# A change to a kernel

A Trainium2 kernel in Tile. Each change is traced through the code before it is run; then its result is given, and at the end why.

## The inputs

From the reference program:

~~~python
D_MODEL = 1024
BATCH = 1
SEQ = 2048
DEPTH = 1
D_MIX = 2 * D_MODEL
M_WIDTH = D_MIX // 2
M_HEADS = 4
M_HD = M_WIDTH // M_HEADS
M_CHUNK = 64
CONV_K = 4
A_WIDTH = D_MIX - M_WIDTH
A_HEADS = 8
A_VHD = A_WIDTH // A_HEADS
A_QKD = A_VHD // 2
Q_BLOCK = 128
N_BUCKETS = 32
MAX_DIST = 128
EPS = 1e-6
SPLIT_SIZES = (M_WIDTH, M_WIDTH, M_WIDTH, M_WIDTH, M_WIDTH, M_HEADS, M_HEADS,
               A_WIDTH, A_WIDTH, A_WIDTH, A_WIDTH)
D_IN = 5 * M_WIDTH + 2 * M_HEADS + 4 * A_WIDTH
kernel_name = "hymba_mlstm_diffattn_hybrid"
_drawn_inputs = setup_inputs
def setup_inputs(seed: int = 0) -> dict:
    key = jax.random.key(seed)
    ks = jax.random.split(key, 20)
    f32 = jnp.float32
    nrm = lambda k, s: jax.random.normal(k, s, f32)
    return {
        "x": nrm(ks[0], (BATCH, SEQ, D_MODEL)),
        "c": nrm(ks[1], (BATCH, D_MODEL)),
        "norm_w": 1.0 + 0.02 * nrm(ks[2], (DEPTH, D_MODEL)),
        "w_ada": 0.3 * D_MODEL ** -0.5 * nrm(ks[3], (DEPTH, D_MODEL, 3 * D_MODEL)),
        "b_ada": 0.01 * nrm(ks[4], (DEPTH, 3 * D_MODEL)),
        "w_in": D_MODEL ** -0.5 * nrm(ks[5], (DEPTH, D_MODEL, D_IN)),
        "b_i": 0.1 * nrm(ks[6], (DEPTH, M_HEADS)),
        "b_f": jnp.linspace(3.0, 6.0, M_HEADS, dtype=f32)[None, :] + 0.1 * nrm(ks[7], (DEPTH, M_HEADS)),
        "conv_q_w": CONV_K ** -0.5 * nrm(ks[8], (DEPTH, CONV_K, M_WIDTH)),
        "conv_k_w": CONV_K ** -0.5 * nrm(ks[9], (DEPTH, CONV_K, M_WIDTH)),
        "m_norm_w": 1.0 + 0.02 * nrm(ks[10], (DEPTH, M_WIDTH)),
        "lambda_q1": 0.1 * nrm(ks[11], (DEPTH, A_QKD)),
        "lambda_k1": 0.1 * nrm(ks[12], (DEPTH, A_QKD)),
        "lambda_q2": 0.1 * nrm(ks[13], (DEPTH, A_QKD)),
        "lambda_k2": 0.1 * nrm(ks[14], (DEPTH, A_QKD)),
        "a_norm_w": 1.0 + 0.02 * nrm(ks[15], (DEPTH, A_VHD)),
        "rel_bias": 0.5 * nrm(ks[16], (N_BUCKETS, A_HEADS)),
        "w_out": D_MIX ** -0.5 * nrm(ks[17], (DEPTH, D_MIX, D_MODEL)),
        "final_norm_w": 1.0 + 0.02 * nrm(ks[18], (D_MODEL,)),
    }
def setup_inputs(seed=0):
    import zlib
    import numpy as np
    out = dict(_drawn_inputs(seed))
    spreads = {}
    factors = {'norm_w': 8.0,
     'b_ada': 8.0,
     'b_i': 200.0,
     'b_f': 2.739,
     'conv_q_w': 4.28,
     'conv_k_w': 4.174,
     'm_norm_w': 150.683,
     'lambda_q1': 6.966,
     'lambda_k1': 8.0,
     'lambda_q2': 8.0,
     'lambda_k2': 8.0,
     'a_norm_w': 120.134,
     'rel_bias': 5.043,
     'final_norm_w': 25.344}
    for name, (base, spread) in spreads.items():
        noise = np.random.default_rng([zlib.crc32(name.encode()), seed]).standard_normal(out[name].shape)
        drawn = base * np.exp(spread * noise) if base else spread * noise
        out[name] = __import__('jax').numpy.asarray(drawn.astype(out[name].dtype))
    for name, factor in factors.items():
        out[name] = (out[name] * factor).astype(out[name].dtype)
    return out
~~~

## The kernel

This version passes the check below. Parts that the changes do not touch are left out, as marked.

~~~python
import heapq
import numpy as np
import concourse.bass as bass
import concourse.tile as tile
from concourse import mybir
F32 = mybir.dt.float32
F32R = mybir.dt.float32r
AF = mybir.ActivationFunctionType
ALU = mybir.AluOpType
AX = mybir.AxisListType
PSUM = bass.MemoryType.PSUM
DRAM = bass.MemoryType.DRAM
P = 128
S = 2048
D = 1024
NT = S // P
KT = D // P
MH = 4
MD = 256
AH = 8
EPS = 1e-6
BIG = 1e30
C_MQ, C_MK, C_MV, C_MO, C_MZ, C_MI = 0, 1024, 2048, 3072, 4096, 5120
C_AQ = 5128
C_AK, C_AV, C_AZ = C_AQ + 1024, C_AQ + 2048, C_AQ + 3072
def bucket_table():
# ... lines 27 to 30 left out
    b = np.where(n < 16, n, large)
    t = np.zeros((33, 384), np.float32)
    for xx in range(383):
        nn = 255 - xx
        if nn >= 0:
            t[b[nn], xx] = 1.0
        else:
            t[32, xx] = 1.0
    t[32, 383] = 1.0
    return t
NR = 36864
NF = 14888
ATT = 16384
W0 = 28672
MST = 8192
SML = 10272
RAW = 11296
TMP = 13344
def shaped(a, shape):
    if len(shape) == 2:
        return a.rearrange("p (a b) -> p a b", a=shape[0])
    if len(shape) == 3:
        return a.rearrange("p (a b c) -> p a b c", a=shape[0], b=shape[1])
    return a
class Lane:
    def __init__(self, prog, name):
        self.prog, self.name = prog, name
    def __getattr__(self, method):
        def note(*args, **kwargs):
            self.prog.note(self.name, method, args, kwargs)
        return note
class Program:
    LANES = ("tensor", "vector", "scalar", "gpsimd", "sync")
    CELL = {"SB": 32, "PSUM": 512, "DRAM": 512}
    SELF = {"tensor": 0.0, "vector": 130.0, "scalar": 150.0, "gpsimd": 130.0, "sync": 0.0}
    CROSS = {"tensor": 420.0, "vector": 180.0, "scalar": 200.0, "gpsimd": 180.0, "sync": 100.0}
    def __init__(self):
        self.ops = []
        self.wrote, self.read = {}, {}
        self.hold = None
        for n in self.LANES:
            setattr(self, n, Lane(self, n))
# ... lines 73 to 100 left out
    def width(ap):
        n = 1
        for d in ap.shape[1:]:
            n *= d
        return n
# ... lines 106 to 156 left out
        ops = self.ops
# ... lines 158 to 203 left out
    def issue(self, nc):
        for k in self.order():
            lane, method, args, kwargs = self.ops[k][:4]
            getattr(getattr(nc, lane), method)(*args, **kwargs)
class K:
    def __init__(self, tc, ins, out):
        self.tc = tc
        self.nc = Program()
        self.i = ins
        self.out = out
    def r(self, off, shape):
        return shaped(self.ar[:, off:off + int(np.prod(shape))], shape)
    def f(self, off, shape, dt=F32, parts=P):
        a = self.af[0:parts, off:off + int(np.prod(shape))]
        return shaped(a if dt is F32 else a.bitcast(dt), shape)
    def split(self, hi, lo, src, scale=1.0, lo_eng=None):
        nc = self.nc
        nc.scalar.activation(hi, src, AF.Copy, scale=scale)
        hf = hi.bitcast(F32)
        if scale == 1.0:
            (lo_eng or nc.vector).tensor_tensor(lo, src, hf, op=ALU.subtract)
        else:
            nc.vector.scalar_tensor_tensor(lo, src, scale, hf, op0=ALU.mult, op1=ALU.subtract)
    def build(self):
        tc, nc = self.tc, self.nc
        with tc.tile_pool(name="cst", bufs=1) as cst, \
             tc.tile_pool(name="ps", bufs=1, space=PSUM) as ps, \
             tc.tile_pool(name="dr", bufs=1, space=DRAM) as dr, \
# ... lines 232 to 234 left out
            self.ar = cst.tile([P, NR], F32R, name="ar")
            self.af = cst.tile([P, NF], F32, name="af")
            self.banks()
            self.constants()
            self.columns()
            self.load_x(0)
            for g in range(4):
                self.adaln(g)
                at = len(nc.ops) - 1
                self.make_h(0, (2 * g, 2 * g + 1))
            nc.hold = at
            self.load_x(1)
            self.make_h(1)
            self.spill_h(0)
            self.spill_h(1)
            self.phase_a(0)
            self.gate_rows(0)
            self.late_constants()
            self.bias_tiles()
            self.out_gate()
            self.load_x(2)
            self.load_x(3)
            self.make_h(2)
            self.make_h(3)
            self.spill_h(2)
            self.spill_h(3)
            self.attention(0)
            self.phase_a(1)
            self.gate_rows(1)
            self.gates()
            self.attention(1)
            self.phase_m(0)
            self.phase_m(1)
            self.mlstm()
            self.out_proj()
            nc.issue(tc.nc)
    def scratch(self):
        dr = self.dr
        def d(name, shape):
            return dr.tile(shape, F32, name=name)
        self.dQ = [d(f"dQ{h}", [2, P, S]) for h in range(AH)]
# ... lines 276 to 282 left out
        self.dG = [d(f"dG{t}", [P, 8, 512]) for t in range(4)]
        self.dH = [d(f"dH{t}", [2, P, KT, 512]) for t in range(4)]
        self.dC = [d(f"dC{t}", [P, 8, 512]) for t in range(4)]
        self.dB = d("dB", [P, D])
        self.dT = [d(f"dT{h}", [P * 513]) for h in range(AH)]
        self.dM = d("dM", [64, P])
    def banks(self):
        ps = self.ps
        self.ring = {
            "S": [ps.tile([P, 1024], F32, name=f"ps_S{j}") for j in range(2)],
            "tr": [ps.tile([P, 512], F32, name="ps_tr")],
            "pv": [ps.tile([P, 512], F32, name="ps_pv")],
            "pj": [ps.tile([P, 512], F32, name=f"ps_pj{j}") for j in range(2)],
        }
        self.ring["mm"] = [t[:, j * 512:(j + 1) * 512] for t in self.ring["S"] for j in range(2)]
        self.ring["hh"] = self.ring["mm"] + self.ring["tr"] + self.ring["pv"]
        self.turn = {t: 0 for t in self.ring}
    def psum(self, tag, name=None):
        r = self.ring[tag]
        self.turn[tag] += 1
        return r[self.turn[tag] % len(r)]
    def constants(self):
        nc, cst = self.nc, self.cst
        from concourse.masks import make_identity
        self.ident = cst.tile([P, P], F32, name="ident")
        make_identity(self.tc.nc, self.ident)
        self.ones = cst.tile([P, P], F32, name="ones")
        nc.gpsimd.memset(self.ones, 1.0)
        self.half = cst.tile([P, 8], F32, name="half")
        nc.gpsimd.memset(self.half, -0.5)
        self.tri = cst.tile([P, P], F32, name="tri")
        nc.gpsimd.affine_select(self.tri, self.ones, pattern=[[1, P]], compare_op=ALU.is_ge,
                                fill=0.0, base=0, channel_multiplier=-1)
        self.hst = cst.tile([P, 3, NT], F32, name="hst")
        self.halo = cst.tile([P, 16, 3], F32, name="halo")
        nc.gpsimd.memset(self.halo, 0.0)
    def late_constants(self):
        nc, cst = self.nc, self.cst
        cw = self.cols[:, 104:168]
        nc.vector.tensor_scalar(cw[:, 0:32], cw[:, 0:32], 1.0 / 64.0, None, op0=ALU.mult)
        self.cw = cw.rearrange("p (j k c) -> p j k c", j=2, k=4)
        self.mnw = self.cols[:, 96:104]
        nc.vector.tensor_scalar(self.mnw, self.mnw, 0.25, None, op0=ALU.mult)
        self.anw = self.cols[:, 168:169]
        nc.vector.tensor_scalar(self.anw, self.anw, 0.4, None, op0=ALU.mult)
        self.bif = cst.tile([P, 8], F32, name="bif")
        nc.sync.dma_start(out=self.bif[:, 0:4], in_=self.i["b_i"][0:1, :].to_broadcast([P, 4]))
        nc.sync.dma_start(out=self.bif[:, 4:8], in_=self.i["b_f"][0:1, :].to_broadcast([P, 4]))
        lq = self.f(MST, [4, 64])
        for j, nm in enumerate(("lambda_q1", "lambda_k1", "lambda_q2", "lambda_k2")):
            nc.sync.dma_start(out=lq[:, j, :], in_=self.i[nm][0:1, :].to_broadcast([P, 64]))
        lt = self.f(MST + 256, [2, 64])
        ls = cst.tile([P, 2], F32, name="ls")
        self.nlam = cst.tile([P, 1], F32, name="nlam")
        for j in range(2):
            nc.vector.tensor_tensor(lt[:, j, :], lq[:, 2 * j, :], lq[:, 2 * j + 1, :], op=ALU.mult)
        nc.vector.tensor_reduce(ls, lt, axis=AX.X, op=ALU.add)
        nc.scalar.activation(ls, ls, AF.Exp)
        nc.vector.tensor_tensor(self.nlam, ls[:, 1:2], ls[:, 0:1], op=ALU.subtract)
        nc.vector.tensor_scalar(self.nlam, self.nlam, -0.2, None, op0=ALU.add)
    def rsqrt(self, dst, src, scale, n, tmp):
        nc = self.nc
        nc.vector.tensor_scalar(tmp, src, scale, EPS, op0=ALU.mult, op1=ALU.add)
        nc.gpsimd.tensor_tensor(dst, tmp, self.half[:, :n], op=ALU.pow)
    def ht(self, slot, lo):
        return self.r(slot * 8192 + lo * 4096, [KT, 512])
    def wring(self, lo):
        return self.r(W0 + lo * 3072, [KT, 3 * P])
    def columns(self):
        nc, cst = self.nc, self.cst
        self.cols = cst.tile([P, 169], F32, name="cols")
        i = self.i
        sets = (((0, i["c"][0]), (32, i["b_ada"][0, 0:2048]), (64, i["norm_w"][0]), (96, i["m_norm_w"][0])),
                ((0, i["conv_q_w"][0].rearrange("k c -> (k c)")), (32, i["conv_k_w"][0].rearrange("k c -> (k c)")),
                 (64, i["a_norm_w"][0])))
        for n, (vecs, parts) in enumerate(zip(sets, (104, 65))):
            rows = self.f(RAW + n * P, [P], parts=parts)
            if n == 0:
                nc.gpsimd.memset(rows, 0.0)
            for at, src in vecs:
                nc.sync.dma_start(out=rows[at:at + src.shape[0] // P, :], in_=src.rearrange("(k p) -> k p", p=P))
            pt = self.psum("pj")
            nc.tensor.transpose(pt[:, 0:parts], rows, self.ident[0:parts, 0:parts])
            nc.vector.tensor_copy(self.cols[:, 104 * n:104 * n + parts], pt[:, 0:parts])
        c8 = self.cols[:, 0:8]
        th = cst.tile([P, KT], F32, name="cth")
        nc.scalar.activation(th, c8, AF.Tanh, scale=0.5)
        self.sc = cst.tile([P, KT], F32, name="sc")
        nc.vector.scalar_tensor_tensor(self.sc, th, 1.0, c8, op0=ALU.add, op1=ALU.mult)
        nc.vector.tensor_scalar(self.sc, self.sc, 0.5, None, op0=ALU.mult)
        self.shift = cst.tile([P, KT], F32, name="shift")
        self.gsc = cst.tile([P, KT], F32, name="gsc")
    def adaln(self, g):
        nc = self.nc
        acc = self.f(SML + 512 * (g % 2), [2, 256])
        for s in range(2):
            slab = self.f((0, 2048, MST)[(2 * g + s) % 3], [4, 2, 256])
            rows = self.i["w_ada"][0, s * 512:(s + 1) * 512, :]
            for q in range(2):
# ... lines 382 to 384 left out
            for j in range(4):
                k = 4 * s + j
                if k == 0:
                    nc.vector.tensor_scalar(acc, slab[:, j], self.sc[:, 0:1], None, op0=ALU.mult)
                else:
                    nc.vector.scalar_tensor_tensor(acc, slab[:, j], self.sc[:, k:k + 1], acc,
                                                   op0=ALU.mult, op1=ALU.add)
        pm = self.psum("pj")
        ks = slice(2 * g, 2 * g + 2)
        for q, dst in ((1, self.gsc), (0, self.shift)):
            for j in range(2):
                nc.tensor.matmul(pm[:, 2 * q + j:2 * q + j + 1], acc[:, q, j * P:(j + 1) * P], self.ones[:, 0:1],
                                 start=True, stop=True)
            nc.vector.tensor_tensor(dst[:, ks], pm[:, 2 * q:2 * q + 2],
                                    self.cols[:, 32 + 8 * q + 2 * g:34 + 8 * q + 2 * g], op=ALU.add)
        nc.vector.scalar_tensor_tensor(self.gsc[:, ks], self.gsc[:, ks], 1.0,
                                       self.cols[:, 64 + 2 * g:66 + 2 * g], op0=ALU.add, op1=ALU.mult)
    def load_x(self, tg):
        nc = self.nc
        x = self.i["x"][0]
        junk = self.f(TMP, [1024]) if tg else self.ring["S"][0]
        ss, tmp, rr = (self.hst[:, q, 4 * tg:4 * tg + 4] for q in range(3))
        for j in range(4):
            t = tg * 4 + j
            xt = self.f(4096 * (1 - tg % 2) + 1024 * j, [1024])
            nc.sync.dma_start(out=xt, in_=x[t * P:(t + 1) * P, :])
            nc.scalar.activation(junk, xt, AF.Square, accum_out=ss[:, j:j + 1])
            self.rsqrt(rr[:, j:j + 1], ss[:, j:j + 1], 1.0 / D, 1, tmp[:, j:j + 1])
            nc.vector.tensor_scalar(xt, xt, rr[:, j:j + 1], None, op0=ALU.mult)
    def make_h(self, tg, ks=range(KT)):
        nc = self.nc
        ybuf = [self.f((TMP if tg == 0 else MST) + 512 * j, [512]) for j in range(3)]
        xt = [self.f(4096 * (1 - tg % 2) + 1024 * j, [1024]) for j in range(4)]
        for k in ks:
            pt = self.psum("hh" if tg == 0 else "pj")
            for j in range(4):
                nc.tensor.transpose(pt[:, j * P:(j + 1) * P], xt[j][:, k * P:(k + 1) * P], self.ident)
            y = ybuf[k % 3]
            nc.scalar.activation(y, pt, AF.Identity, bias=self.shift[:, k:k + 1], scale=self.gsc[:, k:k + 1])
            hi = self.ht(tg % 2, 0)[:, k, :]
            if tg == 0:
                nc.scalar.activation(hi, y, AF.Copy)
            else:
                nc.vector.tensor_copy(hi, y)
            eng = nc.vector if k % 2 and tg else nc.gpsimd
            eng.tensor_tensor(self.ht(tg % 2, 1)[:, k, :], y, hi.bitcast(F32), op=ALU.subtract)
    def spill_h(self, tg):
        for lo in range(2):
            self.nc.sync.dma_start(out=self.dH[tg][lo], in_=self.ht(tg % 2, lo).bitcast(F32))
    def load_h(self, half):
        for tg in (2 * half, 2 * half + 1):
            for lo in range(2):
                self.nc.sync.dma_start(out=self.ht(tg % 2, lo).bitcast(F32), in_=self.dH[tg][lo])
    def out_gate(self):
        nc = self.nc
        ga, gb = self.f(4096, [1024]), self.f(5120, [1024])
        for k in range(KT):
            slab = self.f(6144 + 1024 * (k % 2), [1024])
            nc.sync.dma_start(out=slab, in_=self.i["w_ada"][0, k * P:(k + 1) * P, 2048:3072])
            if k == 0:
                nc.vector.tensor_scalar(ga, slab, self.sc[:, 0:1], None, op0=ALU.mult)
            else:
                nc.vector.scalar_tensor_tensor(ga, slab, self.sc[:, k:k + 1], ga, op0=ALU.mult, op1=ALU.add)
        nc.sync.dma_start(out=gb, in_=self.i["b_ada"][0:1, 2048:3072].to_broadcast([P, 1024]))
        for n in range(2):
            pg = self.psum("pv")
            cs = slice(n * 512, (n + 1) * 512)
            nc.tensor.matmul(pg, self.ones, ga[:, cs], start=True, stop=True)
            nc.vector.tensor_tensor(gb[:, cs], pg, gb[:, cs], op=ALU.add)
        nc.sync.dma_start(out=self.dB, in_=gb)
    def gate_rows(self, half):
        nc, cst = self.nc, self.cst
        G = self.r(34816, [KT, 16])
        if half == 0:
            gw = self.f(TMP + 1024, [KT, 8])
            nc.sync.dma_start(out=gw, in_=self.i["w_in"][0, :, C_MI:C_MI + 8].rearrange("(k p) c -> p k c", p=P))
            nc.vector.tensor_copy(G[:, :, 0:8], gw)
            nc.vector.tensor_tensor(G[:, :, 8:16], gw, G[:, :, 0:8].bitcast(F32), op=ALU.subtract)
            self.pre = cst.tile([P, NT, 8], F32, name="pre")
        gr = self.f(TMP, [1024], parts=16)
        for tg in range(2):
            pg = self.psum("tr")
            n = 0
            for k in range(KT):
                for lo in range(2):
                    nc.tensor.matmul(pg[0:16, :], G[:, k, :], self.ht(tg, lo)[:, k, :],
                                     start=(n == 0), stop=(n == 15))
                    n += 1
            nc.vector.tensor_copy(gr[:, tg * 512:(tg + 1) * 512], pg[0:16, :])
        pt = self.psum("tr")
        ptv = pt[:, 0:128].rearrange("p (c g) -> p c g", g=16)
        for c in range(8):
            nc.tensor.transpose(ptv[:, c, :], gr[:, c * P:(c + 1) * P], self.ident[0:16, 0:16])
        pre = self.pre[:, 8 * half:8 * half + 8, :]
        nc.vector.tensor_copy(pre, ptv[:, :, 8:16])
        nc.vector.tensor_tensor(pre, ptv[:, :, 0:8], pre, op=ALU.add)
    def gates(self):
        nc, cst = self.nc, self.cst
        ao = TMP
        def tmp_(n, parts=P):
            nonlocal ao
            a = self.f(ao, [n], parts=parts)
            ao += n
            return a
        pre = self.pre
        nc.vector.tensor_tensor(pre, pre, self.bif.unsqueeze(1).to_broadcast([P, NT, 8]), op=ALU.add)
        def t64(name):
            return cst.tile([P, 64], F32, name=name)
# ... lines 493 to 520 left out
        bl = cst.tile([64, 1], F32, name="bl")
# ... lines 522 to 534 left out
        nc.vector.tensor_tensor(rows[:, 3, :], rows[:, 0, :], rows[:, 2, :], op=ALU.max)
        p2 = self.psum("tr", "ps_r2")
        nc.tensor.transpose(p2[0:64, 0:1], rows[:, 2, :], self.ident[0:1, 0:1])
        mp = cst.tile([64, 1], F32, name="mp")
        nc.vector.tensor_copy(mp, p2[0:64, 0:1])
        nc.vector.tensor_scalar(cm, cm, mp, None, op0=ALU.max)
        nc.sync.dma_start(out=self.dM, in_=cm)
        p3 = self.psum("pv", "ps_r3")
        nc.tensor.transpose(p3[:, 0:64], cm, self.ident[0:64, 0:64])
        nc.tensor.matmul(p3[:, 64:192], self.ones[0:1, :], rows[:, 2:4, :], start=True, stop=True)
        mall = tmp_(192)
        nc.vector.tensor_copy(mall, p3[:, 0:192])
        self.g_u = u
        self.g_iw, self.g_fl, self.g_ws, self.g_dc = (t64(f"ge{j}") for j in range(4))
        M, mprev, ML = mall[:, 0:64], mall[:, 64:128], mall[:, 128:192]
        nc.vector.tensor_tensor(self.g_iw, mprev, M, op=ALU.subtract)
        nc.vector.tensor_tensor(self.g_fl, b, M, op=ALU.add)
        nc.vector.tensor_tensor(self.g_ws, u, ML, op=ALU.subtract)
        nc.vector.tensor_tensor(self.g_dc, mprev, ML, op=ALU.subtract)
        nc.scalar.activation(self.g_iw, self.g_iw, AF.Exp)
        nc.scalar.activation(self.g_fl, self.g_fl, AF.Exp, scale=-1.0)
        nc.scalar.activation(self.g_ws, self.g_ws, AF.Exp)
        nc.scalar.activation(self.g_dc, self.g_dc, AF.Exp)
    def load_w(self, c0, slot, ncol=P):
        nc = self.nc
        w = self.i["w_in"][0]
        for j in range(ncol // P):
            raw = self.f(RAW + (self.nw % 2) * 1024, [KT, P])
            self.nw += 1
            cs = slice((slot + j) * P, (slot + j + 1) * P)
            hi, lo = self.wring(0)[:, :, cs], self.wring(1)[:, :, cs]
            hold, nc.hold = nc.hold, (nc.hold if self.nw > 2 else None)
            nc.sync.dma_start(out=raw, in_=w[:, c0 + j * P:c0 + (j + 1) * P].rearrange("(k p) c -> p k c", p=P))
            nc.hold = hold
            nc.scalar.activation(hi, raw, AF.Copy)
            nc.gpsimd.tensor_tensor(lo, raw, hi.bitcast(F32), op=ALU.subtract)
        cs = slice(slot * P, slot * P + ncol)
        return self.wring(0)[:, :, cs], self.wring(1)[:, :, cs]
    def proj_c(self, w, slot, name):
        nc = self.nc
        hi, lo = w
        pj = self.psum("pj", name)
        h0, h1 = self.ht(slot, 0), self.ht(slot, 1)
        for k in range(KT):
            nc.tensor.matmul(pj, hi[:, k, :], h0[:, k, :], start=(k == 0), stop=False)
            nc.tensor.matmul(pj, hi[:, k, :], h1[:, k, :], start=False, stop=False)
            nc.tensor.matmul(pj, lo[:, k, :], h0[:, k, :], start=False, stop=(k == KT - 1))
        return pj
    def proj_t(self, w, slot, j2, name):
        nc = self.nc
        hi, lo = w
        pj = self.psum("pj", name)
        h0, h1 = self.ht(slot, 0), self.ht(slot, 1)
        for j in range(2):
            ts = slice((2 * j2 + j) * P, (2 * j2 + j + 1) * P)
            o = pj[:, j * 256:(j + 1) * 256]
            for k in range(KT):
                nc.tensor.matmul(o, h0[:, k, ts], hi[:, k, :], start=(k == 0), stop=False)
                nc.tensor.matmul(o, h0[:, k, ts], lo[:, k, :], start=False, stop=False)
                nc.tensor.matmul(o, h1[:, k, ts], hi[:, k, :], start=False, stop=(k == KT - 1))
        return pj
    def phase_a(self, half):
        nc = self.nc
        if half == 0:
            self.nw, self.wa, self.wc = 0, 0, 2
        tgs = (2 * half, 2 * half + 1)
        st = 0
        def stage():
            nonlocal st
            st += 1
            o = MST + (st % 2) * 1024
            return self.f(o, [512], F32R), self.f(o + 512, [512], F32R)
        def head_qk(c0, slot, dst, scale, nm):
            w = self.load_w(c0, slot)
            for tg in tgs:
                pj = self.proj_c(w, tg % 2, f"ps_a{nm}_{tg}")
                hi, lo = stage()
                self.split(hi, lo, pj, scale)
                ts = slice(tg * 512, (tg + 1) * 512)
                nc.sync.dma_start(out=dst[0][:, ts], in_=hi.bitcast(F32))
                nc.sync.dma_start(out=dst[1][:, ts], in_=lo.bitcast(F32))
        def head_z(h, slot):
            w = self.load_w(C_AZ + P * h, slot)
            for tg in tgs:
                pj = self.proj_c(w, tg % 2, f"ps_az{h}_{tg}")
                hi, lo = stage()
                th, zg = hi.bitcast(F32), lo.bitcast(F32)
                nc.scalar.activation(th, pj, AF.Tanh, scale=0.5)
                nc.vector.scalar_tensor_tensor(zg, th, 1.0, pj, op0=ALU.add, op1=ALU.mult)
                nc.sync.dma_start(out=self.dZ[h][:, tg * 512:(tg + 1) * 512], in_=zg)
        a, c = self.wa, self.wc
        for pr in range(AH // 2):
            h0 = 2 * pr
            head_qk(C_AQ + P * h0, c, self.dQ[h0], -0.125, f"q{h0}")
            head_qk(C_AQ + P * (h0 + 1), a, self.dQ[h0 + 1], -0.125, f"q{h0 + 1}")
            head_qk(C_AK + P * h0, 1, self.dK[h0], 1.0, f"k{h0}")
            head_qk(C_AK + P * (h0 + 1), c, self.dK[h0 + 1], 1.0, f"k{h0 + 1}")
            w = self.load_w(C_AV + 256 * pr, min(a, 1), 256)
            for tg in tgs:
                for j2 in range(2):
                    pj = self.proj_t(w, tg % 2, j2, f"ps_av{pr}_{tg}_{j2}")
                    hi, lo = stage()
                    self.split(hi, lo, pj)
                    t0 = tg * 512 + j2 * 256
                    for s, buf in ((0, hi), (1, lo)):
                        bv = buf.bitcast(F32).rearrange("p (j h e) -> p j h e", j=2, h=2)
                        for hh in range(2):
                            nc.sync.dma_start(
                                out=self.dV[h0 + hh][s][t0:t0 + 256, :].rearrange("(j p) e -> p j e", p=P),
                                in_=bv[:, :, hh, :])
            head_z(h0, c)
            head_z(h0 + 1, 1)
            a, c = c, a
        self.wa, self.wc = a, c
    def bias_tiles(self):
        nc, cst = self.nc, self.cst
        rb = cst.tile([33, AH], F32, name="rb")
        nc.gpsimd.memset(rb, BIG)
        rl = cst.tile([32, AH], F32, name="rl")
        nc.sync.dma_start(out=rb[0:32, :], in_=self.i["rel_bias"])
        nc.sync.dma_start(out=rl, in_=self.i["rel_bias"][31:32, :].to_broadcast([32, AH]))
        nc.vector.tensor_tensor(rb[0:32, :], rl, rb[0:32, :], op=ALU.subtract)
        tb = self.f(SML, [384], parts=33)
        nc.sync.dma_start(out=tb, in_=self.i["bucket_table"])
        lh = self.f(SML + 384, [P], parts=33)
        sb = self.f(SML + 512, [384])
        for h in range(AH):
            nc.vector.tensor_scalar(lh, self.ones[0:33, :], rb[:, h:h + 1], None, op0=ALU.mult)
            pb = self.psum("tr", f"ps_T{h}")
            nc.tensor.matmul(pb[:, 0:384], lh, tb, start=True, stop=True)
            nc.vector.tensor_copy(sb, pb[:, 0:384])
            dst = self.dT[h].rearrange("(p c) -> p c", c=513)[:, 0:384]
            nc.sync.dma_start(out=dst, in_=sb)
    def attention(self, half):
        nc, cst = self.nc, self.cst
        ke_ = S // 2 * (half + 1)
        Kt = self.r(ATT, [2, S])
        Vt = self.r(ATT + 4096, [2, NT, P])
        qbuf = [self.r(ATT + 8192 + 1024 * j, [2, 2, 256]) for j in range(2)]
        wbuf = [(self.r(o, [512]), self.r(o + 512, [512]))
                for o in (ATT + 10240, ATT + 11264, 34944, 35968)[:3]]
        en = ke_
        ebuf = [self.f(en * j, [en]) for j in range(4)]
        T = self.f(SML, [256])
        zt = self.f(SML + 256, [256])
        sqb = self.f(SML + 512, [256])
        dgb = sqb
        c_ = self.f(SML + 768, [256])
        NS = 4
        if half == 0:
            self.nwb = 0
            self.at_small = (
                [cst.tile([P, 4], F32, name=f"mn{j}") for j in range(NS)],
                [cst.tile([P, 1], F32, name=f"nm{j}") for j in range(NS)],
                [cst.tile([P, 2, 2], F32, name=f"Z{j}") for j in range(NS)],
                [cst.tile([P, 2], F32, name=f"rZ{j}") for j in range(NS)],
                [cst.tile([P, 6], F32, name=f"ss{j}") for j in range(2)])
        mnt, nmt, Zt, rt, sst = self.at_small
        ne = 0
        nm_i = 0
        for h in range(AH):
            for m in range(2):
                for s in range(2):
                    nc.sync.dma_start(out=Kt[s * 64:(s + 1) * 64, m, 0:ke_].bitcast(F32),
                                      in_=self.dK[h][s][m * 64:(m + 1) * 64, 0:ke_])
            for s in range(2):
                nc.sync.dma_start(out=Vt[:, s, 0:ke_ // P].bitcast(F32),
                                  in_=self.dV[h][s][0:ke_, :].rearrange("(t p) e -> p t e", p=P))
            nc.sync.dma_start(out=T, in_=self.dT[h][127:127 + P * 512].rearrange("(p c) -> p c", c=512)[:, 0:256])
            for pi in range(4 * half, 4 * half + 4):
                q0 = pi * 256
                Qt = qbuf[pi % 2]
                for m in range(2):
                    for r in range(2):
# ... lines 709 to 713 left out
                for bq in range(2):
# ... lines 715 to 722 left out
                    Z = Zt[sid]
# ... lines 724 to 765 left out
                    w.append(e[0])
                pv = self.psum("pv", f"ps_o{h}_{pi}")
                o = pv[:, 0:256]
                for g in range(pi + 1):
                    last = g == pi
                    tr = self.psum("tr", f"ps_w{h}_{pi}_{g}")
                    blocks = [(2 * g, 0), (2 * g, 1)] + ([] if last else [(2 * g + 1, 0)]) + [(2 * g + 1, 1)]
                    for n, (kb, bq) in enumerate(blocks):
                        nc.tensor.transpose(tr[:, n * P:(n + 1) * P], w[bq][:, kb * P:(kb + 1) * P], self.ident)
                    nn = len(blocks) * P
                    hi, lo = wbuf[self.nwb % 3]
                    self.nwb += 1
                    nc.scalar.activation(hi[:, 0:nn], tr[:, 0:nn], AF.Copy)
                    nc.vector.tensor_tensor(lo[:, 0:nn], tr[:, 0:nn], hi[:, 0:nn].bitcast(F32), op=ALU.subtract)
                    for kk in range(2):
                        kb = 2 * g + kk
                        cs = slice(kk * 256, nn) if kk else slice(0, 256)
                        oo = o[:, 128:256] if (last and kk) else o
                        nc.tensor.matmul(oo, Vt[:, 0, kb, :], hi[:, cs], start=(g == 0 and kk == 0), stop=False)
                        nc.tensor.matmul(oo, Vt[:, 0, kb, :], lo[:, cs], start=False, stop=False)
                        nc.tensor.matmul(oo, Vt[:, 1, kb, :], hi[:, cs], start=False, stop=(last and kk == 1))
                nc.scalar.activation(sqb, o, AF.Square)
                ps = self.psum("tr", f"ps_ss{h}_{pi}")
                for bq in range(2):
                    nc.tensor.matmul(ps[:, bq:bq + 1], sqb[:, bq * P:(bq + 1) * P], self.ones[:, 0:1],
                                     start=True, stop=True)
                s6 = sst[pi % 2]
                self.rsqrt(s6[:, 2:4], ps[:, 0:2], 1.0 / P, 2, s6[:, 0:2])
                for bq in range(2):
                    nc.gpsimd.tensor_scalar(dgb[:, bq * P:(bq + 1) * P], self.ident, s6[:, 2 + bq:3 + bq], 1.0,
                                            op0=ALU.mult, op1=ALU.mult)
                nc.vector.scalar_tensor_tensor(c_, o, self.anw, zt, op0=ALU.mult, op1=ALU.mult)
                nc.tensor.matmul(pv[:, 256:512], self.ones, dgb, start=True, stop=True)
                nc.vector.tensor_tensor(c_, pv[:, 256:512], c_, op=ALU.mult)
                nc.sync.dma_start(out=self.dA[pi // 2][:, h, (pi % 2) * 256:(pi % 2 + 1) * 256], in_=c_)
    def phase_m(self, half):
        nc = self.nc
        bufs = [(self.f(MST + 1040 * j, [515]), self.f(MST + 1040 * j + 516, [512])) for j in range(2)]
        nb = 0
        def stage():
            nonlocal nb
            nb += 1
            return bufs[nb % 2]
        def conv(qk, hm, sub, slot):
            ct = 2 * hm + sub
            dst = self.dMK if qk else self.dMQ
            hl = self.halo[:, qk * 8 + ct, :]
            cw = self.cw[:, qk, :, ct:ct + 1]
            w = self.load_w((C_MK if qk else C_MQ) + P * ct, slot)
            for tg in range(2):
                pj = self.proj_c(w, tg, "")
                xin, acc = stage()
                nc.vector.tensor_copy(xin[:, 0:3], hl)
                nc.scalar.activation(xin[:, 3:515], pj, AF.Copy)
                nc.vector.tensor_copy(hl, xin[:, 512:515])
                nc.vector.tensor_scalar(acc, xin[:, 3:515], cw[:, 3], None, op0=ALU.mult)
                for j in (2, 1, 0):
                    nc.vector.scalar_tensor_tensor(acc, xin[:, j:j + 512], cw[:, j], acc,
                                                   op0=ALU.mult, op1=ALU.add)
                th = xin[:, 0:512]
                nc.scalar.activation(th, acc, AF.Tanh, scale=0.5 if qk else 32.0)
                nc.vector.scalar_tensor_tensor(acc, th, 1.0, acc, op0=ALU.add, op1=ALU.mult)
                nc.sync.dma_start(out=dst[2 * half + tg][:, ct, :], in_=acc)
        def value(hm, slot):
            w = self.load_w(C_MV + 256 * hm, slot, 256)
            for tg in range(2):
                for j2 in range(2):
                    pj = self.proj_t(w, tg, j2, "")
                    out = stage()[1]
                    nc.scalar.activation(out, pj, AF.Copy)
                    nc.sync.dma_start(
                        out=self.dMV[2 * half + tg][j2 * 256:(j2 + 1) * 256, hm, :]
                        .rearrange("(j p) e -> p j e", p=P),
                        in_=out.rearrange("p (j e) -> p j e", j=2))
# ... lines 840 to 865 left out
    def mlstm(self):
        nc, cst = self.nc, self.cst
        o = 0
        def alloc(*shape):
            nonlocal o
            a = self.f(o, list(shape))
            o += int(np.prod(shape))
            return a
# ... lines 874 to 885 left out
        sm = [cst.tile([P, 8, 4], F32, name=f"sm{j}") for j in range(2)]
        bst = cst.tile([P, 4, 6], F32, name="bst")
        mv = cst.tile([P, 4, 2], F32, name="mvt")
        for c in range(NT):
# ... lines 890 to 941 left out
            den = num[:, :, 256]
            nc.vector.tensor_scalar(s[:, 0], den, -1.0, None, op0=ALU.mult)
            nc.vector.tensor_tensor(s[:, 0], den, s[:, 0], op=ALU.max)
            nc.vector.tensor_tensor(s[:, 0], s[:, 0], self.g_fl[:, 4 * c:4 * c + 4], op=ALU.max)
# ... lines 946 to 950 left out
            for h in range(MH):
                nc.vector.tensor_scalar(hn, num[:, h, 0:256], mv[:, h, 0:1], s[:, 6, h:h + 1],
                                        op0=ALU.subtract, op1=ALU.mult)
                pH = self.psum("mm")
                for dt in range(2):
                    nc.tensor.transpose(pH[:, dt * P:(dt + 1) * P], hn[:, dt * P:(dt + 1) * P], self.ident)
                for dt in range(2):
                    j = 2 * h + dt
                    nc.vector.scalar_tensor_tensor(gT[:, j, :], pH[:, dt * P:(dt + 1) * P],
                                                   self.mnw[:, j:j + 1], gT[:, j, :], op0=ALU.mult, op1=ALU.mult)
            nc.sync.dma_start(out=self.dC[g][:, :, cs], in_=gT)
    def out_proj(self):
        nc, cst = self.nc, self.cst
        gb = self.f(6944, [1024])
        stg = [self.f(o, [1024]) for o in (SML, MST, MST + 1024)]
        cat_f = [self.f(MST, [8, P]), self.f(MST + 1024, [8, P])]
        xt = self.f(RAW, [1024])
        fnw = self.f(RAW + 1024, [1024])
        junk = self.f(SML, [1024])
        ch, cl = self.r(32768, [16, P]), self.r(34816, [16, P])
        def wo(k, lo):
            return self.r(((k + 8) % 16) * 2048 + lo * 1024, [1024])
        nc.sync.dma_start(out=gb, in_=self.dB)
        nc.sync.dma_start(out=fnw, in_=self.i["final_norm_w"].rearrange("(o d) -> o d", o=1).to_broadcast([P, 1024]))
        for k in range(16):
            raw = stg[0 if k < 6 else k % 3]
            nc.sync.dma_start(out=raw, in_=self.i["w_out"][0, k * P:(k + 1) * P, :])
            nc.vector.tensor_tensor(raw, raw, gb, op=ALU.mult)
            nc.scalar.activation(wo(k, 0), raw, AF.Copy)
            nc.vector.tensor_tensor(wo(k, 1), raw, wo(k, 0).bitcast(F32), op=ALU.subtract)
        fs = [cst.tile([P, 3], F32, name=f"fs{j}") for j in range(2)]
        for c in range(NT):
            g, cs = c // 4, slice((c % 4) * P, (c % 4 + 1) * P)
            for m, src in ((0, self.dC), (1, self.dA)):
                nc.sync.dma_start(out=cat_f[m], in_=src[g][:, :, cs])
                for q in range(2):
                    fs_, rs = slice(4 * q, 4 * q + 4), slice(8 * m + 4 * q, 8 * m + 4 * q + 4)
                    nc.scalar.activation(ch[:, rs, :], cat_f[m][:, fs_, :], AF.Copy)
                    nc.gpsimd.tensor_tensor(cl[:, rs, :], cat_f[m][:, fs_, :], ch[:, rs, :].bitcast(F32),
                                            op=ALU.subtract)
            nc.sync.dma_start(out=xt, in_=self.i["x"][0, c * P:(c + 1) * P, :])
            for n in range(2):
                ns = slice(n * 512, (n + 1) * 512)
                po = self.psum("pj")
                for k in range(16):
                    nc.tensor.matmul(po, ch[:, k, :], wo(k, 0)[:, ns], start=(k == 0), stop=False)
                    nc.tensor.matmul(po, ch[:, k, :], wo(k, 1)[:, ns], start=False, stop=False)
                    nc.tensor.matmul(po, cl[:, k, :], wo(k, 0)[:, ns], start=False, stop=(k == 15))
                nc.vector.tensor_tensor(xt[:, ns], po, xt[:, ns], op=ALU.add)
            f = fs[c % 2]
            nc.scalar.activation(junk, xt, AF.Square, accum_out=f[:, 0:1])
            self.rsqrt(f[:, 2:3], f[:, 0:1], 1.0 / D, 1, f[:, 1:2])
            nc.vector.scalar_tensor_tensor(xt, xt, f[:, 2:3], fnw, op0=ALU.mult, op1=ALU.mult)
            nc.sync.dma_start(out=self.out[c * P:(c + 1) * P, :], in_=xt)
_INS = ["x", "c", "norm_w", "w_ada", "b_ada", "w_in", "b_i", "b_f", "conv_q_w", "conv_k_w",
        "m_norm_w", "lambda_q1", "lambda_k1", "lambda_q2", "lambda_k2", "a_norm_w",
        "rel_bias", "w_out", "final_norm_w"]
def kernel(**inputs):
# ... lines 1009 to 1014 left out
    for name, a in given.items():
        arrays[f"in_{name}_dram"] = a
        aps[name] = nc.dram_tensor(f"in_{name}_dram", a.shape, mybir.dt.from_np(a.dtype),
                                   kind="ExternalInput").ap()
    out = nc.dram_tensor("out_0_dram", (S, D), F32, kind="ExternalOutput").ap()
# ... lines 1020 to 1024 left out
~~~

## The check

Each version is built for the chip and then run in the instruction-level simulator with its race detector on. The run must end, and the outputs must be finite and agree with the reference within bounds. A version can fail by a data race, a semaphore race, a deadlock, NaN or inf, wrong values, a read of memory that it has not written, or a refusal by the build. The simulator fills memory that was never written with NaN and refuses most reads of bytes that still belong to an earlier tile. Tile gives a tile its slot at its first write; tiles of one tag take their slots in the order in which the code first writes them, while other ready work may be reordered; a deadlock over slots is found when the kernel is built.

## Change 1, to the kernel above

~~~diff
--- before.py
+++ after.py
@@ -40,7 +40,9 @@
     return t
 NR = 36864
 NF = 14888
-ATT = 16384
+HT = (0, 8192, 16384, 0)
+KV = 8192
+ATT = 24576
 W0 = 28672
 MST = 8192
 SML = 10272
@@ -245,21 +247,17 @@
             nc.hold = at
             self.load_x(1)
             self.make_h(1)
-            self.spill_h(0)
-            self.spill_h(1)
-            self.phase_a(0)
-            self.gate_rows(0)
-            self.late_constants()
-            self.bias_tiles()
-            self.out_gate()
-            self.load_x(2)
-            self.load_x(3)
-            self.make_h(2)
+            self.hs = HT[0:2]
+            mid = iter((lambda: (self.late_constants(), self.bias_tiles(), self.spill_h(0), self.spill_h(1)),
+                        lambda: (self.out_gate(), self.gate_rows(0)),
+                        lambda: (self.load_x(2), self.make_h(2), self.load_x(3))))
+            self.phase_a(0, mid)
             self.make_h(3)
+            self.hs = HT[2:4]
+            self.attention(0)
+            self.phase_a(1)
             self.spill_h(2)
             self.spill_h(3)
-            self.attention(0)
-            self.phase_a(1)
             self.gate_rows(1)
             self.gates()
             self.attention(1)
@@ -345,7 +343,7 @@
         nc.vector.tensor_scalar(tmp, src, scale, EPS, op0=ALU.mult, op1=ALU.add)
         nc.gpsimd.tensor_tensor(dst, tmp, self.half[:, :n], op=ALU.pow)
     def ht(self, slot, lo):
-        return self.r(slot * 8192 + lo * 4096, [KT, 512])
+        return self.r(self.hs[slot] + lo * 4096, [KT, 512])
     def wring(self, lo):
         return self.r(W0 + lo * 3072, [KT, 3 * P])
     def columns(self):
@@ -406,31 +404,31 @@
         ss, tmp, rr = (self.hst[:, q, 4 * tg:4 * tg + 4] for q in range(3))
         for j in range(4):
             t = tg * 4 + j
-            xt = self.f(4096 * (1 - tg % 2) + 1024 * j, [1024])
+            xt = self.f((0 if tg == 1 else 4096) + 1024 * j, [1024])
             nc.sync.dma_start(out=xt, in_=x[t * P:(t + 1) * P, :])
             nc.scalar.activation(junk, xt, AF.Square, accum_out=ss[:, j:j + 1])
             self.rsqrt(rr[:, j:j + 1], ss[:, j:j + 1], 1.0 / D, 1, tmp[:, j:j + 1])
             nc.vector.tensor_scalar(xt, xt, rr[:, j:j + 1], None, op0=ALU.mult)
     def make_h(self, tg, ks=range(KT)):
         nc = self.nc
-        ybuf = [self.f((TMP if tg == 0 else MST) + 512 * j, [512]) for j in range(3)]
-        xt = [self.f(4096 * (1 - tg % 2) + 1024 * j, [1024]) for j in range(4)]
+        ybuf = [self.f((TMP if tg == 0 else 0) + 512 * j, [512]) for j in range(3)]
+        xt = [self.f((0 if tg == 1 else 4096) + 1024 * j, [1024]) for j in range(4)]
         for k in ks:
-            pt = self.psum("hh" if tg == 0 else "pj")
+            pt = self.psum("hh")
             for j in range(4):
                 nc.tensor.transpose(pt[:, j * P:(j + 1) * P], xt[j][:, k * P:(k + 1) * P], self.ident)
             y = ybuf[k % 3]
             nc.scalar.activation(y, pt, AF.Identity, bias=self.shift[:, k:k + 1], scale=self.gsc[:, k:k + 1])
-            hi = self.ht(tg % 2, 0)[:, k, :]
-            if tg == 0:
+            hi, lo = (self.r(HT[tg] + 4096 * j, [KT, 512])[:, k, :] for j in range(2))
+            if tg == 0 and k < 6:
                 nc.scalar.activation(hi, y, AF.Copy)
             else:
                 nc.vector.tensor_copy(hi, y)
-            eng = nc.vector if k % 2 and tg else nc.gpsimd
-            eng.tensor_tensor(self.ht(tg % 2, 1)[:, k, :], y, hi.bitcast(F32), op=ALU.subtract)
+            eng = nc.vector if k % 2 and (tg or k > 5) else nc.gpsimd
+            eng.tensor_tensor(lo, y, hi.bitcast(F32), op=ALU.subtract)
     def spill_h(self, tg):
         for lo in range(2):
-            self.nc.sync.dma_start(out=self.dH[tg][lo], in_=self.ht(tg % 2, lo).bitcast(F32))
+            self.nc.sync.dma_start(out=self.dH[tg][lo], in_=self.r(HT[tg] + 4096 * lo, [KT, 512]).bitcast(F32))
     def load_h(self, half):
         for tg in (2 * half, 2 * half + 1):
             for lo in range(2):
@@ -563,7 +561,7 @@
             self.nw += 1
             cs = slice((slot + j) * P, (slot + j + 1) * P)
             hi, lo = self.wring(0)[:, :, cs], self.wring(1)[:, :, cs]
-            hold, nc.hold = nc.hold, (nc.hold if self.nw > 2 else None)
+            hold, nc.hold = nc.hold, None
             nc.sync.dma_start(out=raw, in_=w[:, c0 + j * P:c0 + (j + 1) * P].rearrange("(k p) c -> p k c", p=P))
             nc.hold = hold
             nc.scalar.activation(hi, raw, AF.Copy)
@@ -593,7 +591,7 @@
                 nc.tensor.matmul(o, h0[:, k, ts], lo[:, k, :], start=False, stop=False)
                 nc.tensor.matmul(o, h1[:, k, ts], hi[:, k, :], start=False, stop=(k == KT - 1))
         return pj
-    def phase_a(self, half):
+    def phase_a(self, half, mid=iter(())):
         nc = self.nc
         if half == 0:
             self.nw, self.wa, self.wc = 0, 0, 2
@@ -645,6 +643,9 @@
             head_z(h0, c)
             head_z(h0 + 1, 1)
             a, c = c, a
+            for step in mid:
+                step()
+                break
         self.wa, self.wc = a, c
     def bias_tiles(self):
         nc, cst = self.nc, self.cst
@@ -668,11 +669,11 @@
     def attention(self, half):
         nc, cst = self.nc, self.cst
         ke_ = S // 2 * (half + 1)
-        Kt = self.r(ATT, [2, S])
-        Vt = self.r(ATT + 4096, [2, NT, P])
-        qbuf = [self.r(ATT + 8192 + 1024 * j, [2, 2, 256]) for j in range(2)]
+        Kt = self.r(KV, [2, S])
+        Vt = self.r(KV + 4096, [2, NT, P])
+        qbuf = [self.r(ATT + 1024 * j, [2, 2, 256]) for j in range(2)]
         wbuf = [(self.r(o, [512]), self.r(o + 512, [512]))
-                for o in (ATT + 10240, ATT + 11264, 34944, 35968)[:3]]
+                for o in (ATT + 2048, ATT + 3072, 34944)]
         en = ke_
         ebuf = [self.f(en * j, [en]) for j in range(4)]
         T = self.f(SML, [256])
@@ -969,7 +970,7 @@
         junk = self.f(SML, [1024])
         ch, cl = self.r(32768, [16, P]), self.r(34816, [16, P])
         def wo(k, lo):
-            return self.r(((k + 8) % 16) * 2048 + lo * 1024, [1024])
+            return self.r((4, 5, 6, 7, 12, 13, 0, 1, 2, 3, 8, 9, 10, 11, 14, 15)[k] * 2048 + lo * 1024, [1024])
         nc.sync.dma_start(out=gb, in_=self.dB)
         nc.sync.dma_start(out=fnw, in_=self.i["final_norm_w"].rearrange("(o d) -> o d", o=1).to_broadcast([P, 1024]))
         for k in range(16):
~~~

### Trace

1. The hunks in order.
   - Constants: `HT = (0, 8192, 16384, 0)`, `KV = 8192`, and `ATT` moves from 16384 to 24576, all columns of `ar`.
   - `build`: the h work, gate rows, bias tiles and out gate move into `mid` callbacks inside `phase_a(0)`. `make_h(3)` follows it, and the spills of h2 and h3 follow `phase_a(1)`.
   - `ht` reads through `self.hs`.
   - `load_x`: the x tiles lie at column 0 of `af` for group 1 and at 4096 otherwise.
   - `make_h`: `ybuf` moves from `MST` to column 0 for every group but 0. The PSUM ring is now always "hh", the h bases come from `HT`, and some engine choices change.
   - `spill_h` uses `HT[tg]`.
   - `load_w` always clears the hold.
   - `phase_a` takes `mid` and runs one step per head pair.
   - `attention`: new K/V offsets; the Q and `wbuf` offsets are rewritten for the new `ATT` and give the same columns as before.
   - `out_proj`: `wo` uses a new slot permutation.

2. `ar` map. h0 takes 0..8192, h1 8192..16384, h2 16384..24576 and h3 0..8192. `Kt` is [2, 2048] at 8192..12288 and `Vt` is [2,16,128] at 12288..16384. `qbuf` covers 24576..26624. `wbuf` covers 26624..27648, 27648..28672 and 34944..35968. The weight ring is 28672..34816 and `G` is 34816..34944. All of it is below NR = 36864, and no two regions live at the same time overlap.

3. Is `self.hs` set before `ht` first reads it? The early `make_h` calls use `HT[tg]` directly. `self.hs = HT[0:2]` stands before `phase_a(0, mid)`, and `gate_rows(0)` runs inside that call. For half 1, `hs = (16384, 0)`: slot 0 is h2 and slot 1 is h3, which matches `tg % 2`. `load_h` uses the same map for both its writes and its later reads. This closes.

4. The iterator. `for step in mid: step(); break` takes one entry per pair. Pair 0 runs late constants, bias tiles and the spills of h0 and h1. Pair 1 runs the out gate and gate rows. Pair 2 runs `load_x(2), make_h(2), load_x(3)`. Pair 3 finds nothing. The default empty iterator serves `phase_a(1)`. h3 overwrites h0's columns only after `phase_a(0)` has been noted in full, and h0's spill was noted at pair 0.

5. `af` during the mid steps. `late_constants` uses `MST`..8576, shared with the phase A stage buffers; its reads are noted before the next pair's stage writes. `bias_tiles` ends at 10272 + 512 + 384 = 11168, below RAW = 11296. `out_gate` uses 4096..8192 and finishes before `load_x(2)` writes there. `load_x(3)` waits behind `make_h(2)`'s reads, since both use 4096..8192, and pair 3 uses only 8192..10240 and 11296..13344. For groups 2 and 3, `ybuf` at 0..1536 is clear of x at 4096..8192.

6. Group 1 needs the same test. `load_x(1)` puts x at `self.f((0 if tg == 1 else 4096) + 1024 * j, [1024])`, which gives 0..1024, 1024..2048, 2048..3072 and 3072..4096. `make_h(1)` has `ybuf = [self.f((TMP if tg == 0 else 0) + 512 * j, [512]) for j in range(3)]`, which gives 0..512, 512..1024 and 1024..1536. Does the scratch overwrite x tiles still to be transposed?

7. Trips by hand for `make_h(1)`.
   - k = 0: the transposes read columns 0..128 of each x tile. Then `nc.scalar.activation(y, pt, AF.Identity, ...)` writes y0 over `af` 0..512, which is `xt[0][:, 0:512]`.
   - k = 1: `xt[0][:, 128:256]` is `af` 128..256, now holding y0 (channels on partitions, tokens on columns). The transposed block is therefore not x. y1 then covers 512..1024.
   - k = 2: `xt[0][:, 256:384]` also holds y0. y2 covers 1024..1536, the first half of `xt[1]`.
   - k = 3: `xt[0][:, 384:512]` holds y0 and `xt[1][:, 384:512]` (1408..1536) holds y2.
   - k = 4: `xt[0][:, 512:640]` holds y1.
   - k = 7: `xt[0][:, 896:1024]` holds y4, while `xt[1][:, 896:1024]` at 1920..2048 is still x.

   Token tile 4 is wrong for channel blocks 1 to 7, and token tile 5 for block 3.

8. Could a reordering save it? The y0 write and the k = 1 read touch the same bytes of `af`, with the write issued first in program order. Tile tracks such overlaps and supplies the wait, so the read follows the write. A scheduler that respects the dependency gives the corrupted value every time, and the overlap is ordered rather than racing. The body of `order` is left out; legal ordering cannot restore the old bytes, because no copy of normalized x exists elsewhere.

9. Size of the error. The corrupted entries are finite: y0 has a gain near 8 from `norm_w`. Block 1 of tile 4 becomes about 8 times too large, and block 4 passes through the gain again, about 64 times. These h1 values feed q, k, v, z, the gates and, through `spill_h(1)`, the mLSTM path. Outputs at rows 512..639, and later rows that attend to them, move far from the reference.

10. Could this become inf instead? Block 4 can drive the gate inputs into the hundreds, and `nc.scalar.activation(self.g_fl, self.g_fl, AF.Exp, scale=-1.0)` can then overflow if b + M falls below about -88. Lines of `gates` and `mlstm` that settle this are left out, so it stays possible only. The wrong finite h1 is certain.

11. Remaining places. Ring "hh" cycles six PSUM banks that attention and gates also use, with uses noted in sequence. GpSimd's `lo` subtraction reads only `y` and `hi`, both in SBUF. The `wo` slots 4,5,6,7,12,13,0,1,2,3,8,9,10,11,14,15 are distinct and end at 32768, exactly where `ch` begins. No new tile or pool slot is added, so nothing here forms a slot cycle.

12. Weighing. The build, space and ordering show no fault in the printed lines. The overlap of `ybuf` with x in `make_h(1)` is certain on every schedule and reads written, live bytes of the same tile, so no unwritten-memory refusal arises. An overflow in the gates is the lesser alternative. The forecast is finite wrong values.

Verdict before the run: it gives wrong values (chance of passing: 3 in 100).

### Result

The version produced NaN or inf.

~~~text
NonfiniteError: dt.float32@ge1_186_set:[[64, 128], [1, 64]]_acted has 31 nonfinite elements, 0.37841796875%
~~~

## Trying a fix

Steps 6 to 8 found the fault: `make_h(1)` puts `ybuf` over its own x tiles. The message shows step 10's outcome: `ge1` is `g_fl`, and 31 of its 128 × 64 values are nonfinite. Group 1 needs scratch outside columns 0..4096 of `af`; `MST` served it before.

~~~diff
--- before.py
+++ after.py
@@ -412,5 +412,5 @@
     def make_h(self, tg, ks=range(KT)):
         nc = self.nc
-        ybuf = [self.f((TMP if tg == 0 else 0) + 512 * j, [512]) for j in range(3)]
+        ybuf = [self.f((TMP, MST, 0, 0)[tg] + 512 * j, [512]) for j in range(3)]
         xt = [self.f((0 if tg == 1 else 4096) + 1024 * j, [1024]) for j in range(4)]
         for k in ks:
~~~

Group 1's scratch becomes 8192..9728 of `af`, clear of its x at 0..4096; groups 2 and 3 keep 0..1536, clear of x at 4096..8192. The `adaln` slabs and phase A stages share the new bytes, but only before and after `make_h(1)`. No space or tile is added. The remaining risk is a fault of the new `ar` layout in left-out lines of `phase_m` or `mlstm`, hidden so far by the overflow; the printed offsets show none. Chance of passing: 90 in 100.

The patched version passed the check.

The pass confirms that separate scratch for group 1 cures the fault: no live x is overwritten, and the `ge1` overflow is gone, which the run shows but a chip has not. The patch adds no wait as such; it shares `MST` with the `adaln` slabs and the phase A stages, as the first kernel did. Nothing of the change is given up except group 1's move of scratch, and no other printed place needs mending.

## Why change 1 failed

Overlap arithmetic in the code decides the case: scratch and x are views of one tile `af`, and ordering their accesses cannot keep x bytes that later transposes still need. The first kernel was protected by `MST` = 8192, above group 1's x. The path from wrong h1 to overflow through the partly unprinted `gates` is likely. A chip would also be harmed: live x is overwritten in program order before its read.

The trace in hindsight. Steps 6 to 8 found the fault. Step 10 and the ranking in step 12 chose the wrong symptom: "so it stays possible only" and "the lesser alternative". The trace assumed that values would stay finite up to the output comparison. Step 10's own estimate, gate inputs in the hundreds, was not weighed against the threshold it quoted, -88. The printed `nc.scalar.activation(self.g_fl, self.g_fl, AF.Exp, scale=-1.0)` follows `b + M` with no clamp between them, and the run stopped at that tensor, ahead of any output comparison. Those lines gave no ground for ranking overflow as the lesser alternative, though the unprinted part of `gates` leaves the exact b and M unproved.

Step 9 names only rows 512..639 as directly wrong; by step 7, tile 5 (rows 640..767) is directly wrong too.

The recounts of step 7 hold.

To carry over. When a change moves scratch or inputs inside one large tile, intersect their ranges for every group that takes the branch, and where they meet ask whether the overwritten bytes are still to be read. If wrong values follow, carry their size to the first unclamped `Exp` before choosing between wrong values and inf.
